# A change to a kernel

A Trainium2 kernel in Tile. Each change is traced through the code before it is run; then its result is given, and at the end why.

## The inputs

From the reference program:

~~~python
D_MODEL = 1024
BATCH = 1
SEQ = 512
DEPTH = 1
GRID_W = 64
CTX_LEN = 256
GLA_HEADS = 4
GLA_DK = 64
GLA_DV = 128
GLA_KEY = GLA_HEADS * GLA_DK
GLA_VAL = GLA_HEADS * GLA_DV
GLA_RANK = 16
GLA_CHUNK = 64
GATE_NORMALIZER = 16.0
POOL_WINDOWS = (2, 4, 8, 16)
POOL_GROUPS = 4
POOL_CH = 128
POOL_WIDTH = POOL_GROUPS * POOL_CH
N_BRANCHES = 2
N_EXPERTS = 16
D_EXPERT = 1024
EC_CAPACITY = 2
EPS = 1e-6
CTX_COLS = (GLA_KEY, GLA_VAL, GLA_RANK, GLA_RANK)
N_CTX_COLS = GLA_KEY + GLA_VAL + 2 * GLA_RANK
ALL_COLS = (N_CTX_COLS, GLA_KEY, GLA_VAL, POOL_WIDTH, N_BRANCHES * D_MODEL)
D_IN = N_CTX_COLS + GLA_KEY + GLA_VAL + POOL_WIDTH + N_BRANCHES * D_MODEL
DEPTH_2 = 2
HEAD_DIM = 64
ROPE_THETA = 10000.0
NORM_EPS = 1e-6
QUERY_BLOCK = 128
N_MEM = 256
SWA_HEADS = 8
SWA_KV_HEADS = 2
SWA_WINDOW = 128
NSA_HEADS = 8
NSA_KV_GROUPS = 2
NSA_CMP_BLOCK = 32
NSA_CMP_STRIDE = 16
NSA_SEL_BLOCK = 64
NSA_N_SEL = 16
NSA_WINDOW = 512
NSA_FORCE_BONUS = 1e4
MLA_HEADS = 8
N_BRANCH = 3
def setup_inputs(seed=0):
    out = dict(first_inputs(seed))
    for name, value in second_inputs(seed + 1).items():
        if name != "x":
            out[name + "_2"] = value
    return out
def setup_inputs(seed=0):
    import zlib
    import numpy as np
    out = dict(_drawn_inputs(seed))
    spreads = {}
    factors = {'ctx': 2.72,
     'c_ctx': 3.761,
     'norm1_g': 6.382,
     'norm2_g': 7.023,
     'b_decay': 6.935,
     'gla_norm_g': 8.0,
     'swa_sinks_2': 5.187,
     'nsa_pe_k_2': 8.0,
     'nsa_pe_v_2': 2.712,
     'mla_q_norm_2': 4.65,
     'mla_kv_norm_2': 2.802,
     'norm_xattn_2': 3.425}
    for name, (base, spread) in spreads.items():
        noise = np.random.default_rng([zlib.crc32(name.encode()), seed]).standard_normal(out[name].shape)
        drawn = base * np.exp(spread * noise) if base else spread * noise
        out[name] = jnp.asarray(drawn.astype(out[name].dtype))
    for name, factor in factors.items():
        out[name] = (out[name] * factor).astype(out[name].dtype)
    return out
~~~

## The kernel

This version passes the check below. Parts that the changes do not touch are left out, as marked.

~~~python
import concourse.bass as bass
import concourse.tile as tile
from concourse import mybir
F32 = mybir.dt.float32
F32R = mybir.dt.float32r
I32 = mybir.dt.int32
U8 = mybir.dt.uint8
AF = mybir.ActivationFunctionType
ALU = mybir.AluOpType
AX = mybir.AxisListType.X
P = 128
T = 512
NT = 4
CT = 256
D = 1024
ND = 8
EPS = 1e-6
NEG = -1e30
class Kern:
# ... lines 20 to 22 left out
    def bank(self, tag, bufs):
        return self.psum.tile([P, 512], F32, tag=tag, name=tag, bufs=bufs)
    def hi_lo(self, src, hi, lo, scale=None):
        nc = self.nc
        if scale is None:
            nc.scalar.copy(hi, src)
            nc.vector.tensor_tensor(lo, src, hi.bitcast(F32), op=ALU.subtract)
        else:
            nc.scalar.activation(hi, src, AF.Copy, scale=scale)
            nc.vector.scalar_tensor_tensor(lo, src, scale, hi.bitcast(F32), op0=ALU.mult, op1=ALU.subtract)
    def wraw(self, src, r0, nk, c0, C):
        raw = self.wp.tile([P, self.WR], F32, tag="wr", name="wr", bufs=self.WRB)
        raw = raw[:, :nk * C].rearrange("p (k c) -> p k c", c=C)
        self.nc.sync.dma_start(raw, src[r0:r0 + nk * P, c0:c0 + C].rearrange("(k p) c -> p k c", p=P))
        return raw
    def wtiles(self, nk, C):
        hi = self.wp.tile([P, self.WR], F32R, tag="wh", name="wh", bufs=self.WHB)
        lo = self.wp.tile([P, self.WR], F32R, tag="wl", name="wl", bufs=self.WHB)
        return tuple(t[:, :nk * C].rearrange("p (k c) -> p k c", c=C) for t in (hi, lo))
    def wload(self, src, r0, nk, c0, C):
        raw = self.wraw(src, r0, nk, c0, C)
        hi, lo = self.wtiles(nk, C)
        self.hi_lo(raw, hi, lo)
        return hi, lo
    def mm3(self, ps, w, x, ks, start=True, stop=True):
        nc = self.nc
        n = len(ks)
        for i, (kw, kx) in enumerate(ks):
# ... lines 51 to 53 left out
    def proj_T(self, ps, w, c, M, x, n0, N, nk, start=True, stop=True, k0=0):
        self.mm3(
            ps,
            tuple((lambda k, t=t: t[:, k, c:c + M]) for t in w),
            tuple((lambda k, t=t: t[:, k, n0:n0 + N]) for t in x),
            [(k, k0 + k) for k in range(nk)], start, stop,
        )
    def proj_tok(self, ps, w, c, C, x, n0, nk, start=True, stop=True, k0=0):
# ... lines 62 to 67 left out
            nc.tensor.matmul(ps, xl, wh, start=False, stop=stop and k == nk - 1)
    def sq_acc(self, acc, src, first, N):
        nc = self.nc
        if first:
            nc.scalar.activation(acc, src, AF.Square)
            return
        sq = self.sp.tile([P, 512], F32, tag="tm", name="sq", bufs=5)
        nc.scalar.activation(sq[:, :N], src, AF.Square)
# ... lines 76 to 90 stand in the diff
        for t in range(nt):
            tm = self.cp.tile([P, D], F32, tag="tm", name="tm", bufs=4)
            nc.scalar.dma_start(tm, src[t * P:(t + 1) * P, :])
            if t == 0:
                tms = []
            tms.append(tm)
        for k in range(ND):
            ps = self.bank("t", 2)
            for t in range(nt):
                nc.tensor.transpose(ps[:, t * P:(t + 1) * P], tms[t][:, k * P:(k + 1) * P], self.ident)
            (nc.scalar.copy if k % 2 else nc.vector.tensor_copy)(dst[:, k], ps[:, :ntok])
    def columns(self, name, parts):
        nc = self.nc
        n = sum(v.shape[0] // P for v in parts)
        rows = self.tmp("rows")[:, :P]
        cols = self.cst.tile([P, n], F32, name=name)
        r, offs = 0, []
        for v in parts:
            m = v.shape[0] // P
            nc.gpsimd.dma_start(rows[r:r + m, :], v.rearrange("(k p) -> k p", p=P))
            offs.append(r)
            r += m
        ps = self.bank(self.pst, 2)
        nc.tensor.transpose(ps[:, :n], rows[:n, :], self.ident[:n, :n])
        nc.vector.tensor_copy(cols, ps[:, :n])
        return cols, offs
    def run(self):
        tc, nc, a = self.tc, self.nc, self.a
        with tc.tile_pool(name="cst", bufs=1) as self.cst:
            cst = self.cst
            self.pst = "t"
            self.xT = cst.tile([P, ND, T], F32, name="xT")
            self.ident = self.const("k_ident")
            self.ones = cst.tile([P, P], F32, name="ones")
            nc.vector.memset(self.ones, 1.0)
            self.block1()
            self.block2()
    def const(self, name, dt=F32, pool=None):
        src = self.a[name]
        t = (pool or self.cst).tile(list(src.shape), dt, name=name)
        self.nc.gpsimd.dma_start(t, src)
        return t
    def block1(self):
        tc, nc, a = self.tc, self.nc, self.a
        self.WR, self.WRB, self.WHB = 1024, 3, 2
        with tc.tile_pool(name="wp1", bufs=1) as self.wp, tc.tile_pool(name="b1", bufs=1) as self.sp, tc.tile_pool(name="dr1", bufs=1, space=bass.MemoryType.DRAM) as self.dram:
            with tc.tile_pool(name="psA", bufs=1, space=bass.MemoryType.PSUM) as self.psum:
# ... lines 138 to 143 left out
        with tc.tile_pool(name="wpm", bufs=1) as self.wp, tc.tile_pool(name="moe", bufs=1) as self.sp:
            self.moe()
    def ada_first(self):
        nc, a, sp = self.nc, self.a, self.sp
        cc = sp.tile([P, 2, ND], F32, name="cc")
        th = sp.tile([P, 2, ND], F32, name="cth")
        for i, n in enumerate(("c", "c_ctx")):
            nc.scalar.activation(th[:, i], self.c1[n], AF.Tanh, scale=0.5)
# ... lines 152 to 156 left out
        for n in range(4):
            ps = self.bank("mm", 3)
            for q in range(4):
                if q % 2:
                    raw = self.wraw(w, q * 256, 2, n * 512, 512)
                else:
                    raw = self.cp.tile([P, 2, 512], F32, tag="aw", name="aw", bufs=3)
                    nc.sync.dma_start(raw, w[q * 256:q * 256 + 256, n * 512:n * 512 + 512].rearrange("(k p) c -> p k c", p=P))
                for i in range(2):
                    k = 2 * q + i
                    nc.tensor.matmul(ps[:2, :], cc[:, :, k], raw[:, i, :], start=k == 0, stop=k == ND - 1)
            nc.vector.tensor_copy(row[:, n * 512:(n + 1) * 512], ps[:2, :])
        ps = self.bank("t", 2)
        for m in range(16):
            nc.tensor.transpose(ps[:, 2 * m:2 * m + 2], row[:, m * P:(m + 1) * P], self.ident[:2, :2])
        ada = self.cst.tile([P, 2, 16], F32, name="ada01")
        b = self.c1["ada_b"][:, 0:16]
        for i in range(2):
            nc.vector.tensor_tensor(ada[:, i], ps[:, 0:32].rearrange("p (m i) -> p i m", i=2)[:, i], b, op=ALU.add)
        for i in range(2):
# ... lines 177 to 191 stand in the diff
                    nc.vector.tensor_scalar(acc, raw[:, i, :], self.cc[:, 0, k:k + 1], None, op0=ALU.mult)
                else:
                    nc.vector.scalar_tensor_tensor(acc, raw[:, i, :], self.cc[:, 0, k:k + 1], acc, op0=ALU.mult, op1=ALU.add)
        ps = self.bank("t", 2)
        for m in range(4):
            nc.tensor.matmul(ps[:, m:m + 1], acc[:, m * P:(m + 1) * P], self.ones[:, 0:1], start=True, stop=True)
        c = slice(4 * n, 4 * n + 4)
        nc.vector.tensor_tensor(self.ada[:, c], ps[:, 0:4], self.c1["ada_b"][:, 16 + 4 * n:20 + 4 * n], op=ALU.add)
        if n == 1:
            self.gt1 = self.ada[:, 0:8]
        if n == 7:
            ada = self.ada
            self.gt1, self.sh2, self.a2, self.gt2 = (ada[:, 8 * i:8 * i + 8] for i in range(4))
            nc.vector.scalar_tensor_tensor(self.a2, self.a2, 1.0, self.c1["norm2_g"], op0=ALU.add, op1=ALU.mult)
    def modulated(self, x, N, a, sh, hi, lo):
        nc, sp = self.nc, self.sp
        acc = sp.tile([P, 512], F32, tag="acc", name="acc", bufs=1)[:, :N]
        for k in range(ND):
            self.sq_acc(acc, x[:, k], k == 0, N)
        r = sp.tile([P, 512], F32, tag="rstd", name="rstd", bufs=1)[:, :N]
        self.rstd(acc, D, N, r)
        for k in range(ND):
            u = sp.tile([P, 512], F32, tag="tm", name="u", bufs=5)[:, :N]
            nc.vector.scalar_tensor_tensor(u, x[:, k], a[:, k:k + 1], r, op0=ALU.mult, op1=ALU.mult)
            nc.scalar.activation(hi[:, k], u, AF.Identity, bias=sh[:, k:k + 1])
            nc.vector.scalar_tensor_tensor(lo[:, k], u, sh[:, k:k + 1], hi[:, k].bitcast(F32), op0=ALU.add, op1=ALU.subtract)
    def mixer1(self):
        tc, nc, a, sp = self.tc, self.nc, self.a, self.sp
        hx = tuple(sp.tile([P, ND, T], F32R, name=f"hx{i}") for i in range(2))
# ... lines 221 to 226 stand in the diff
            kd = [gp.tile([P, T + CT], F32, name=f"kd{h}") for h in range(4)]
            rT = gp.tile([33, T + CT], F32, name="rT")
            nc.vector.memset(rT[32:33, :], 1.0)
            with tc.tile_pool(name="b1c", bufs=1, side="right") as cp:
                self.cp = cp
                x = cp.tile([P, ND, T], F32, name="x")
                cT = cp.tile([P, ND, CT], F32, name="cT")
                hc = tuple(cp.tile([P, ND, CT], F32R, name=f"hc{i}") for i in range(2))
# ... lines 235 to 237 left out
                self.modulated(x, T, ada[:, 0, 8:16], ada[:, 0, 0:8], *hx)
# ... lines 239 to 241 left out
                self.probe("h1", hx[0][:, 0].bitcast(F32))
                both = ((hx, 0, T), (hc, T, CT))
                w = self.wload(W, 0, ND, 768, 32)
                for x, o, N in both:
                    ps = self.bank("mm", 3)
                    self.proj_T(ps[:32, :N], w, 0, 32, x, 0, N, ND)
                    nc.vector.tensor_copy(rT[0:32, o:o + N], ps[:32, :N])
                for b in range(2):
                    w = self.wload(W, 0, ND, b * P, P)
                    for x, o, N in both:
                        ps = self.bank("mm", 3)
                        self.proj_T(ps[:, :N], w, 0, P, x, 0, N, ND)
                        for s in range(2):
                            src = ps[s * 64:s * 64 + 64, :N]
                            nc.scalar.copy(kd[2 * b + s][0:64, o:o + N], src)
                            nc.vector.tensor_copy(kd[2 * b + s][64:128, o:o + N], src)
                for c in range(2):
                    w = [self.wload(W, q * 512, 4, 256 + c * 256, 256) for q in range(2)]
                    for t in range(6):
                        x, n0 = (hx, t * P) if t < 4 else (hc, (t - 4) * P)
                        ps = self.bank("mm", 3)
                        for q in range(2):
                            self.proj_tok(ps[:, :256], w[q], 0, 256, x, n0, 4, start=q == 0, stop=q == 1, k0=4 * q)
                        (nc.scalar.copy if t % 2 else nc.vector.tensor_copy)(vt[:, t, c * 256:c * 256 + 256], ps[:, :256])
            with tc.tile_pool(name="gla", bufs=1) as gp:
                self.gla(gp, hx, kd, vt, rT, og)
                for c in range(ND):
                    for j in range(2):
                        w = self.wload(W, 0, ND, 2080 + j * D + c * P, P)
                        ps = self.bank("mm", 3)
                        self.proj_T(ps, w, 0, P, hx, 0, T, ND)
# ... lines 273 to 314 stand in the diff
        W = a["w_in"][0]
        NC, NX = T // 64, CT // 64
        upb = gp.tile([33, 512], F32, name="upb")
        nc.vector.memset(upb[0:32, :], 0.0)
        for d in range(2):
            nc.gpsimd.dma_start(upb[16 * d:16 * d + 16, 256 * d:256 * d + 256], a["w_decay_up"][0, d])
            nc.gpsimd.dma_start(upb[32:33, 256 * d:256 * d + 256], a["b_decay"][0, d:d + 1])
# ... lines 322 to 324 left out
        for d in range(2):
            nc.vector.tensor_copy(smask[:, d].rearrange("p (t c) -> p t c", c=P), sm[:, d].unsqueeze(1).to_broadcast([P, NT, P]))
        la = gp.tile([P, 6, 512], F32, name="la")
        for t in range(6):
            ps = self.bank("mm", 3)
            nc.tensor.matmul(ps, rT[:, t * P:(t + 1) * P], upb, start=True, stop=True)
            e = gp.tile([P, 512], F32, tag="E", name="e", bufs=2)
            nc.scalar.activation(e, ps, AF.Abs)
            nc.scalar.activation(e, e, AF.Exp, scale=-1.0)
            nc.scalar.activation(e, e, AF.Ln, bias=1.0)
# ... lines 335 to 338 left out
        for h in range(4):
            b, s = divmod(h, 2)
            if s == 0:
                w = self.wload(W, 0, ND, 800 + b * P, P)
                psq = self.bank("mm", 3)
                self.proj_T(psq, w, 0, P, hx, 0, T, ND)
                qs = []
                for s2 in range(2):
                    qd = gp.tile([P, T], F32, tag="qd", name="qd", bufs=2)
                    src = psq[s2 * 64:s2 * 64 + 64, :]
                    nc.scalar.activation(qd[0:64, :], src, AF.Copy, scale=0.125)
                    nc.vector.tensor_scalar(qd[64:128, :], src, 0.125, None, op0=ALU.mult)
                    qs.append(qd)
            qd = qs[s]
            hc = slice(h * P, h * P + P)
# ... lines 354 to 356 left out
            for o, n in ((0, NT), (T, 2)):
                N = n * P
# ... lines 359 to 365 left out
                B, E, M = big("B", 2)[:, :N], big("E", 2)[:, :N], big("M", 2)[:, :N]
                nc.scalar.copy(B, ps[:, :N])
                nc.scalar.activation(E, ps[:, :N], AF.Exp)
                B3, E3, M3 = (x.rearrange("p (n c) -> p n c", c=64) for x in (B, E, M))
                c0 = o // 64
                for d, last in ((0, 63), (1, 0)):
                    r = slice(64 * d, 64 * d + 64)
                    nc.vector.tensor_copy(dec[r, c0:c0 + 2 * n], E3[r, :, last])
                if o == 0:
                    nc.vector.tensor_tensor(q1, qd, E, op=ALU.mult)
                    for d, mid in ((0, 31), (1, 32)):
                        r = slice(64 * d, 64 * d + 64)
                        nc.vector.tensor_tensor(M3[r], B3[r], B3[r, :, mid:mid + 1].to_broadcast([64, 2 * n, 64]), op=ALU.subtract)
                    E = big("E", 2)[:, :N]
                    nc.scalar.activation(E, M, AF.Exp)
                    nc.vector.tensor_tensor(q2, qd, E, op=ALU.mult)
                    E = big("E", 2)[:, :N]
                    nc.scalar.activation(E, M, AF.Exp, scale=-1.0)
                    nc.vector.tensor_tensor(k3, kd[h][:, 0:T], E, op=ALU.mult)
                    M = big("M", 2)[:, :N]
                    M3 = M.rearrange("p (n c) -> p n c", c=64)
                for d, last in ((0, 63), (1, 0)):
                    r = slice(64 * d, 64 * d + 64)
                    nc.vector.tensor_tensor(M3[r], B3[r, :, last:last + 1].to_broadcast([64, 2 * n, 64]), B3[r], op=ALU.subtract)
                E = big("E", 2)[:, :N]
# ... lines 391 to 393 left out
            for g, n in ((0, 4), (4, 2)):
                ps = self.bank("t", 2)
                for i in range(n):
                    nc.tensor.transpose(ps[:, i * P:(i + 1) * P], k4[:, (g + i) * P:(g + i + 1) * P], self.ident)
                (nc.scalar.copy if g else nc.vector.tensor_copy)(
# ... lines 399 to 401 left out
            for t0, n in ((0, 4), (4, 2)):
                for s in range(2):
                    r = slice(64 * s, 64 * s + 64)
# ... lines 405 to 407 left out
                    (nc.scalar.copy if s else nc.vector.tensor_copy)(
                        kv4[:, t0:t0 + n, s], ps[:, :n * P].rearrange("p (n c) -> p n c", c=P))
            S = self.xT[:, 6:8].rearrange("p a (b c) -> p (a b) c", c=P)
            Sc = gp.tile([P, P], F32, tag="Sc", name="Sc", bufs=1)
            def step(dst, src, n, r):
                nc.vector.scalar_tensor_tensor(dst[r], src[r], dec[r, n:n + 1], kv[r, n], op0=ALU.mult, op1=ALU.add)
            seq = []
            for d in range(2):
                r = slice(64 * d, 64 * d + 64)
# ... lines 417 to 419 left out
                one, src = [], kv[:, cn[0]]
                for n in cn[1:-1]:
                    one.append((Sc, src, n, r))
                    src = Sc
                one.append((S[:, xn[0]], src, cn[-1], r))
                for n, m in zip(xn[:-1], xn[1:]):
                    one.append((S[:, m], S[:, n], n, r))
                seq.append(one)
# ... lines 428 to 430 left out
            A = None
            for d in range(2):
                ps = self.bank("s", 2)
                r = slice(64 * d, 64 * d + 64)
                for t in range(NT):
                    tt = slice(t * P, (t + 1) * P)
                    nc.tensor.matmul(ps[:, tt], k3[r, tt], q2[r, tt], start=True, stop=True)
                sc = big("A", 2)
                nc.gpsimd.memset(sc, 0.0)
                nc.vector.copy_predicated(sc, smask[:, d], ps)
                if d:
                    nc.vector.tensor_tensor(A, A, sc, op=ALU.add)
                else:
                    A = sc
            w = self.wload(W, 0, ND, 1056 + h * P, P)
            psg = self.bank("mm", 3)
            self.proj_T(psg, w, 0, P, hx, 0, T, ND)
            th, sg = big("th"), big("sg", 4)
            nc.scalar.activation(th, psg, AF.Tanh, scale=0.5)
            nc.vector.scalar_tensor_tensor(sg, th, 1.0, psg, op0=ALU.add, op1=ALU.mult)
            ps = self.bank("pv", 1)
            for t in range(NT):
                tt = slice(t * P, (t + 1) * P)
# ... lines 454 to 457 left out
            o = big("o")
            nc.vector.tensor_copy(o, ps)
            self.probe(f"o{h}", o)
            acc = sp.tile([P, 512], F32, tag="tm", name="oacc", bufs=5)
            nc.scalar.activation(acc, o, AF.Square)
            r = sp.tile([P, 512], F32, tag="rstd", name="rstd", bufs=1)
            self.rstd(acc, P, T, r)
# ... lines 465 to 476 stand in the diff
                    rows[:, g, t].unsqueeze(2).to_broadcast([P, 8, 64]),
# ... lines 478 to 492 stand in the diff
                for i in range(2):
                    nc.tensor.matmul(ps, ut[i][:, t * P:(t + 1) * P], box[:, t], start=t + i == 0, stop=t == NT - 1 and i == 1)
            m = pp.tile([P, T], F32, tag="pmn", name="pmn", bufs=1)
# ... lines 496 to 502 stand in the diff
            self.mm3(ps, tuple((lambda k, t=t: t[:, 0, :]) for t in wg), ((lambda k: mh[0]), (lambda k: mh[1])), [(0, 0)])
            self.hi_lo(ps, pm[0][:, g], pm[1][:, g], scale=self.c1["pool_scale"][:, g:g + 1])
    def moe(self):
        tc, nc, a, sp = self.tc, self.nc, self.a, self.sp
        E, CAP = 16, 64
        cst = self.cst
        xT = self.xT
        hh = [sp.tile([P, NT, D], F32R, name=f"hh{i}") for i in range(2)]
# ... lines 511 to 516 stand in the diff
            wr = mp.tile([P, ND, E], F32, name="wrt")
# ... lines 518 to 542 stand in the diff
            nc.scalar.activation(aff, aff, AF.Exp)
            nc.vector.reduce_sum(st[:, 1], aff, axis=AX)
            nc.vector.reciprocal(st[:, 1], st[:, 1])
            nc.vector.tensor_tensor(aff, aff, st[:, 1].unsqueeze(2).to_broadcast([P, NT, E]), op=ALU.mult)
            self.probe("aff", aff)
            ps = self.bank("t", 2)
            for t in range(NT):
                nc.tensor.transpose(ps[:E, t * P:(t + 1) * P], aff[:, t, :], self.ident)
            aT = mp.tile([E, T], F32, name="aT")
            nc.vector.tensor_copy(aT, ps[:E, :])
            for i in range(CAP // 8):
                m8 = mp.tile([E, 8], F32, tag="m8", name="m8", bufs=2)
                nc.vector.max(out=m8, in_=aT)
                nc.vector.match_replace(out=aT, in_to_replace=m8, in_values=aT, imm_value=-1.0)
            nc.vector.tensor_scalar(aT, aT, 0.0, None, op0=ALU.is_lt)
            ps = self.bank("t", 2)
            for t in range(NT):
                nc.tensor.transpose(ps[:, t * E:(t + 1) * E], aT[:, t * P:(t + 1) * P], self.ident[:E, :E])
# ... lines 561 to 613 stand in the diff
                    ps = self.bank(tag, 2)
                    for q in range(4):
                        whole_words = q == 3
                        w = self.wraw(src, q * 256, 2, h * 512, 512)
                        if not whole_words:
                            w2 = self.wtiles(2, 512)
                            self.hi_lo(w, *w2)
                        for k in range(2):
                            last = q == 3 and k == 1
                            if whole_words:
                                nc.tensor.matmul(ps, x(2 * q + k).bitcast(F32), w[:, k, :], start=False, stop=last)
                                continue
                            for i in range(2):
                                nc.tensor.matmul(ps, x(2 * q + k), w2[i][:, k, :], start=q + k + i == 0, stop=last and i == 1)
                    pss.append(ps)
                return pss
            def whole(ps, tag):
                b = mp.tile([CAP, 512], F32, tag="half", name="half", bufs=2)
                nc.scalar.copy(b, ps[64:128, :])
                s = mp.tile([CAP, 512], F32, tag=tag, name=tag, bufs=2 if tag == "gs" else 1)
                nc.vector.tensor_tensor(s, ps[0:64, :], b, op=ALU.add)
                return s
            aTs, ys = {}, {}
            def up(e):
                gps = product(a["w_gate_e"][0, e], lambda k: xg[e][:, k, :], "g")
                ups = product(a["w_up_e"][0, e], lambda k: xg[e][:, k, :], "u")
                psT = self.bank("x", 1)
                for h in range(2):
                    g = whole(gps[h], "gs")
                    u = whole(ups[h], "us")
                    th = mp.tile([CAP, 512], F32, tag="th", name="th", bufs=1)
                    nc.scalar.activation(th, g, AF.Tanh, scale=0.5)
                    nc.vector.scalar_tensor_tensor(g, th, 1.0, g, op0=ALU.add, op1=ALU.mult)
                    nc.vector.tensor_tensor(g, g, u, op=ALU.mult)
                    for i in range(4):
                        f = 4 * h + i
                        nc.tensor.transpose(psT[:, f * CAP:(f + 1) * CAP], g[:, i * P:(i + 1) * P], self.ident[:CAP, :CAP])
                t = mp.tile([P, ND, P], F32R, tag="aT", name="aT", bufs=2)
                self.hi_lo(psT.rearrange("p (k s) -> p k s", s=CAP), t[:, :, 0:CAP], t[:, :, CAP:P], scale=0.5)
                aTs[e] = t
            def down(e):
# ... lines 655 to 657 left out
                if s == 0:
                    ys[p] = tuple(mp.tile([P, D], F32R, tag=f"y{i}", name=f"y{i}", bufs=2) for i in range(2))
                r = slice(64 * s, 64 * s + 64)
                for h in range(2):
                    y = whole(yps[h], "gs")
                    c = slice(h * 512, h * 512 + 512)
                    nc.vector.tensor_scalar(y, y, wgt[:, e:e + 1], None, op0=ALU.mult)
                    nc.scalar.copy(ys[p][0][r, c], y)
                    nc.vector.tensor_tensor(ys[p][1][r, c], y, ys[p][0][r, c].bitcast(F32), op=ALU.subtract)
            def scatter(ps_):
                for k in range(ND):
                    ps = self.bank("sc", 1)
                    n = 0
                    for p in ps_:
                        for i in range(2):
                            nc.tensor.matmul(ps, ys[p][i][:, k * P:(k + 1) * P], ohT[:, p, :], start=n == 0, stop=n == 2 * len(ps_) - 1)
                            n += 1
                    nc.vector.scalar_tensor_tensor(xT[:, k], ps, self.gt2[:, k:k + 1], xT[:, k], op0=ALU.mult, op1=ALU.add)
            gather(0)
            for e in range(E + 1):
                if e < E:
# ... lines 679 to 684 stand in the diff
                        scatter([e // 2 - 2, e // 2 - 1])
        self.probe("x2T", xT)
    def unit(self, name, dt=F32R):
        return self.sp.tile([P, 512], dt, tag="un", name=name, bufs=self.NU)
    def tmp(self, name, dt=F32):
        return self.sp.tile([P, 512], dt, tag="tm", name=name, bufs=5)
    def block2(self):
        tc, nc, a = self.tc, self.nc, self.a
        self.WR, self.WRB, self.WHB, self.NU = 1024, 3, 2, 45
        self.pst = "pt"
        with (
            tc.tile_pool(name="cst2", bufs=1) as self.cst,
            tc.tile_pool(name="wp2", bufs=1) as self.wp,
            tc.tile_pool(name="b2", bufs=1) as self.sp,
            tc.tile_pool(name="dr2", bufs=1, space=bass.MemoryType.DRAM) as self.dram,
            tc.tile_pool(name="psD", bufs=1, space=bass.MemoryType.PSUM) as self.psum,
        ):
            self.constants2()
            self.memory()
            xs = [self.xT[:, k] for k in range(ND)]
            r = self.norm_units(xs, None, D)
            for k in range(ND):
                nc.vector.scalar_tensor_tensor(xs[k], xs[k], self.c1["final_norm_g"][:, k:k + 1], r, op0=ALU.mult, op1=ALU.mult)
            self.probe("xb", self.xT)
            for l in range(2):
                self.layer(l)
            self.finish(self.xT, self.cf)
    def constants2(self):
        nc, a, cst = self.nc, self.a, self.cst
# ... lines 714 to 716 left out
        self.g2 = [{n: cols[:, off[l * 6 + i]:] for i, n in enumerate(names)} for l in range(2)]
# ... lines 718 to 721 left out
        self.sink = cst.tile([P, 16], F32, name="sink")
        nc.gpsimd.dma_start(self.sink, a["swa_sinks_2"].rearrange("l h -> (l h)").unsqueeze(0).to_broadcast([P, 16]))
        self.nsink = cst.tile([P, 16], F32, name="nsink")
        nc.vector.tensor_scalar(self.nsink, self.sink, -1.0, None, op0=ALU.mult)
        def rounded(name):
            r = cst.tile([P, 256], F32R, name=name + "r")
            t = self.tmp(name)[:, :256]
# ... lines 729 to 731 left out
        self.identr = cst.tile([P, P], F32R, name="identr")
        nc.vector.tensor_copy(self.identr, self.ident)
        self.mask = rounded("k_mask")
        rot = rounded("k_rot").rearrange("p (n c) -> p n c", c=P)
        self.rot32f = cst.tile([32, 32], F32, name="rot32f")
# ... lines 737 to 739 left out
        pi = self.unit("pos", I32)
        nc.gpsimd.dma_start(pi, a["positions_2"][0:1, :].to_broadcast([P, T]))
# ... lines 742 to 747 left out
        for i in range(2):
# ... lines 749 to 751 left out
            for q, add in ((1, 0.25), (0, 0.0)):
                k = self.tmp("k")
                r = self.tmp("r")
# ... lines 755 to 769 left out
    def norm_units(self, xs, g, n, N=512):
        nc = self.nc
        acc = self.sp.tile([P, 512], F32, tag="acc", name="acc", bufs=1)[:, :N]
# ... lines 773 to 779 left out
        r = self.sp.tile([P, 512], F32, tag="rstd", name="rstd", bufs=1)[:, :N]
# ... lines 781 to 810 left out
    def mmT(self, ps, w, c, M, x, ks, start=True, stop=True, w0=0):
# ... lines 812 to 818 left out
    def block128(self, src, c0, x, nk=ND, tag="mm"):
        w = self.wload(src, 0, nk, c0, P)
        ps = self.bank(tag, 2)
        self.mmT(ps, w, 0, P, x, range(nk))
        return ps
    def rope(self, ps, i, rows=P):
# ... lines 825 to 832 left out
        nc.vector.tensor_tensor(t1, ps, cos, op=ALU.mult)
# ... lines 834 to 852 left out
    def v_stack(self, ps, nt=NT):
# ... lines 854 to 859 left out
        p3 = pt.rearrange("p (t g d) -> p t g d", g=2, d=64)
# ... lines 861 to 867 left out
        return self.sp.tile([P, n], F32, tag=name, name=name, bufs=4)
    def ptile(self, name="p"):
        return self.sp.tile([P, 512], F32, tag="p", name=name, bufs=4)
# ... lines 871 to 880 left out
    def causal(self, passes, v, O, gate=None, start=True, stop=True):
# ... lines 882 to 884 left out
        for u in range(2):
            for t in (2 * u, 2 * u + 1):
                N = (t + 1) * P
# ... lines 888 to 899 left out
            for t in (2 * u, 2 * u + 1):
                N = (t + 1) * P
# ... lines 902 to 916 left out
    def windowed(self, q, k, v, O, h):
# ... lines 918 to 932 left out
        for t in range(NT):
            N = P if t == 0 else 256
# ... lines 935 to 937 left out
        nc.scalar.activation(es, nm, AF.Exp, bias=self.sink[:, h:h + 1])
        nc.vector.tensor_tensor(den, den, es, op=ALU.add)
        nc.vector.reciprocal(rin, den)
        for t in range(NT):
            N = P if t == 0 else 256
# ... lines 943 to 975 left out
    def layer(self, l):
        nc, a, xT, g = self.nc, self.a, self.xT, self.g2[l]
        W = a["w_in_2"][l]
# ... lines 979 to 1025 left out
        def nsa(hd, O):
            gr, hh = divmod(hd, 4)
# ... lines 1028 to 1082 left out
    def branch(self, l, b, gate, o):
        nc, xT = self.nc, self.xT
        W = self.a[("w_br_a_2", "w_br_b_2", "w_br_c_2")[b]][l]
# ... lines 1086 to 1101 left out
    def misc(self, W, h):
        nc = self.nc
        raw = self.wp.tile([P, self.WR], F32, tag="wr", name="wr", bufs=self.WRB)[:, :512].rearrange("p (k c) -> p k c", c=64)
# ... lines 1105 to 1107 left out
        w = self.wp.tile([P, self.WR], F32R, tag="wh", name="wh", bufs=self.WHB).rearrange("p (k c) -> p k c", c=P)
        self.hi_lo(raw, w[:, :, 0:64], w[:, :, 64:128])
        ps = self.bank("mm", 2)
# ... lines 1111 to 1125 left out
        cos, sin, _ = self.rope_t[1]
# ... lines 1127 to 1134 left out
    def compress(self, l, W, h):
# ... lines 1136 to 1142 left out
        for i in range(2):
            ps = self.block128(W, 1280 + i * P, h)
            x = self.sp.tile([P, 528], F32, tag="cx", name="cx", bufs=1)
            for g in range(2):
                src = ps[64 * g:64 * g + 64, :].rearrange("p (m j) -> p j m", j=2)
# ... lines 1148 to 1187 left out
        nc.vector.tensor_tensor(e3, e3, m.unsqueeze(2).to_broadcast([P, 16, 32]), op=ALU.subtract)
# ... lines 1189 to 1194 left out
        nc.vector.tensor_tensor(e3, e3, d.unsqueeze(2).to_broadcast([P, 16, 32]), op=ALU.mult)
        return e
    def mla_heads(self, l, h0, ql, kl, kp, out):
        nc, a = self.nc, self.a
        sc = 96 ** -0.5
        tiles = {h: [self.unit("mq") for _ in range(4)] for h in range(h0, h0 + 4)}
# ... lines 1201 to 1205 left out
        ps = self.bank("mm", 2)
# ... lines 1207 to 1214 left out
        for pp in range(2):
# ... lines 1216 to 1220 left out
        raw = self.wraw(a["mla_w_kv_b_2"][l], 0, 2, h0 * P, 512)
# ... lines 1222 to 1225 left out
        for pp in range(2):
# ... lines 1227 to 1232 left out
        for t in range(NT):
# ... lines 1234 to 1239 left out
            p3 = ps[:, :256].rearrange("p (h d) -> p h d", d=64)
# ... lines 1241 to 1244 left out
    def mem_kv(self, l):
        nc, a, g = self.nc, self.a, self.g2[l]["norm_mem_2"]
        W = a["w_xkv_2"][l]
# ... lines 1248 to 1276 left out
    def cross(self, l, kv):
        nc, a, xT = self.nc, self.a, self.xT
        sc = 128 ** -0.5
# ... lines 1280 to 1322 left out
    def ffn(self, l):
        nc, a, xT = self.nc, self.a, self.xT
        F = 2816
        h = self.norm_units([xT[:, k] for k in range(ND)], self.g2[l]["norm_ffn_2"], D)
        W, Wd = a["w_gate_up_2"][l], a["w_down_2"][l]
# ... lines 1328 to 1348 left out
    def finish(self, x, g):
        nc, sp = self.nc, self.sp
        acc = sp.tile([P, 512], F32, tag="acc", name="acc", bufs=1)
        for k in range(ND):
            self.sq_acc(acc, x[:, k], k == 0, T)
        r = sp.tile([P, 512], F32, tag="rstd", name="rstd", bufs=1)
# ... lines 1355 to 1369 left out
    same = (i[:, None] // 64) == (i[None, :] // 64)
# ... lines 1371 to 1431 left out
~~~

## The check

Each version is built for the chip and then run in the instruction-level simulator with its race detector on. The run must end, and the outputs must be finite and agree with the reference within bounds. A version can fail by a data race, a semaphore race, a deadlock, NaN or inf, wrong values, a read of memory that it has not written, or a refusal by the build. The simulator fills memory that was never written with NaN and refuses most reads of bytes that still belong to an earlier tile. Tile gives a tile its slot at its first write; tiles of one tag take their slots in the order in which the code first writes them, while other ready work may be reordered; a deadlock over slots is found when the kernel is built.

## Change 1, to the kernel above

~~~diff
--- before.py
+++ after.py
@@ -76,15 +76,22 @@
         nc.vector.tensor_tensor(acc, acc, sq[:, :N], op=ALU.add)
     def rstd(self, acc, n, N, dst):
         nc = self.nc
+        nt = N // P
         ps = self.bank(self.pst, 2)
-        nc.tensor.matmul(ps[:, :N], self.ones, acc, start=True, stop=True)
-        v, y, w = (self.tmp("rt")[:, :N] for _ in range(3))
-        nc.vector.tensor_scalar(v, ps[:, :N], 1.0 / n, EPS, op0=ALU.mult, op1=ALU.add)
-        nc.scalar.activation(y, v, AF.Ln)
-        nc.scalar.activation(y, y, AF.Exp, scale=-0.5)
-        nc.vector.tensor_tensor(w, y, y, op=ALU.mult)
-        nc.vector.scalar_tensor_tensor(w, w, -0.5, v, op0=ALU.mult, op1=ALU.mult)
-        nc.vector.scalar_tensor_tensor(dst, w, 1.5, y, op0=ALU.add, op1=ALU.mult)
+        for t in range(nt):
+            nc.tensor.matmul(ps[:, t:t + 1], acc[:, t * P:(t + 1) * P], self.ones[:, 0:1], start=True, stop=True)
+        v, y, w = (self.sp.tile([P, 4], F32, tag="rs", name="rs", bufs=6)[:, :nt] for _ in range(3))
+        nc.vector.tensor_scalar(v, ps[:, :nt], 1.0 / n, EPS, op0=ALU.mult, op1=ALU.add)
+        nc.vector.tensor_scalar(y.bitcast(I32), v.bitcast(I32), 1, None, op0=ALU.logical_shift_right)
+        nc.vector.tensor_scalar(y.bitcast(I32), y.bitcast(I32), -1.0, 1597463007.0, op0=ALU.mult, op1=ALU.add)
+        for _ in range(3):
+            nc.vector.tensor_tensor(w, y, y, op=ALU.mult)
+            nc.vector.scalar_tensor_tensor(w, w, -0.5, v, op0=ALU.mult, op1=ALU.mult)
+            nc.vector.scalar_tensor_tensor(y, w, 1.5, y, op0=ALU.add, op1=ALU.mult)
+        ps = self.bank(self.pst, 2)
+        for t in range(nt):
+            nc.tensor.matmul(ps[:, t * P:(t + 1) * P], y[:, t:t + 1].to_broadcast([P, P]), self.ident, start=True, stop=True)
+        nc.scalar.copy(dst, ps[:, :N])
     def load_T(self, src, ntok, dst):
         nc = self.nc
         nt = ntok // P
@@ -177,15 +184,14 @@
             s = ada[:, i, 8:16]
             nc.vector.scalar_tensor_tensor(s, s, 1.0, self.c1["norm1_g"], op0=ALU.add, op1=ALU.mult)
         return ada
-    def ada_part(self, n, sp):
+    def ada_part(self, n):
         nc = self.nc
         w = self.a["ada_w"][0]
         if n == 0:
             self.ada = self.cst.tile([P, 32], F32, name="ada25")
-        acc = sp.tile([P, 512], F32, tag="adaacc", name="adaacc", bufs=1)
+        acc = self.tmp("adaacc")
         for q in range(4):
-            raw = sp.tile([P, 2, 512], F32, tag="aw", name="aw", bufs=3)
-            nc.sync.dma_start(raw, w[q * 256:q * 256 + 256, 2048 + n * 512:2560 + n * 512].rearrange("(k p) c -> p k c", p=P))
+            raw = self.wraw(w, q * 256, 2, 2048 + n * 512, 512)
             for i in range(2):
                 k = 2 * q + i
                 if k == 0:
@@ -221,6 +227,7 @@
         og = tuple(sp.tile([P, 4, T], F32R, name=f"og{i}") for i in range(2))
         W = a["w_in"][0]
         self.xd = self.dram.tile([ND, P, T], F32, name="xd")
+        self.ud = self.dram.tile([4, P, T], F32, name="ud")
         self.gd = [self.dram.tile([ND, P, T], F32, name=f"gd{j}") for j in range(2)]
         vt = self.xT[:, 0:6]
         with tc.tile_pool(name="gla0", bufs=1) as gp:
@@ -273,42 +280,56 @@
                         g = self.gate_tile()
                         nc.scalar.activation(g, ps, AF.Tanh, scale=0.5)
                         nc.sync.dma_start(self.gd[j][c], g)
+                    if c < 6:
+                        self.ada_part(c)
+                    if c % 2:
+                        w = self.wload(W, 0, ND, 1568 + (c // 2) * P, P)
+                        ps = self.bank("mm", 3)
+                        self.proj_T(ps, w, 0, P, hx, 0, T, ND)
+                        u = self.gate_tile()
+                        nc.scalar.copy(u, ps)
+                        nc.sync.dma_start(self.ud[c // 2], u)
                 self.probe("free_gla", None)
         with tc.tile_pool(name="pm", bufs=1) as mo:
             pm = tuple(mo.tile([P, 4, T], F32R, name=f"pm{i}") for i in range(2))
-            with tc.tile_pool(name="plp", bufs=1, side="right") as pp:
-                self.pool_branch(pp, hx, pm)
             with tc.tile_pool(name="mo", bufs=1) as mo:
+                with tc.tile_pool(name="plp", bufs=1, side="right") as pp:
+                    self.pool_branch(pp, pm)
                 self.mixer1_out(mo, hx, og, pm)
     def gate_tile(self):
         return self.sp.tile([P, T], F32, tag="gate", name="gate", bufs=3)
     def mixer1_out(self, sp, hx, og, pm):
         nc, a = self.nc, self.a
+        r2 = self.cst.tile([P, T], F32, name="r2")
+        y0 = sp.tile([P, ND, T], F32, name="y0")
         y = tuple(sp.tile([P, ND, T], F32R, name=f"y{i}") for i in range(2))
-        for c in range(ND):
-            if c % 2 == 0:
-                self.ada_part(c // 2, sp)
-            ys = []
-            for j, (ww, src) in enumerate((("w_gla_proj", og), ("w_pool_proj", pm))):
+        for j, (ww, src) in enumerate((("w_gla_proj", og), ("w_pool_proj", pm))):
+            for c in range(ND):
+                if j == 0 and c in (2, 5):
+                    self.ada_part(6 + c // 5)
                 g = self.gate_tile()
                 nc.sync.dma_start(g, self.gd[j][c])
                 w = self.wload(a[ww][0], 0, 4, c * P, P)
                 ps = self.bank("mm", 3)
                 self.proj_T(ps, w, 0, P, src, 0, T, 4)
-                yt = sp.tile([P, T], F32, tag="yt", name="yt", bufs=3)
-                nc.vector.scalar_tensor_tensor(yt, g, 1.0, ps, op0=ALU.add, op1=ALU.mult)
-                ys.append(yt)
-            nc.vector.tensor_tensor(ys[0], ys[0], ys[1], op=ALU.add)
-            self.hi_lo(ys[0], y[0][:, c], y[1][:, c], scale=0.5)
+                if j == 0:
+                    nc.vector.scalar_tensor_tensor(y0[:, c], g, 1.0, ps, op0=ALU.add, op1=ALU.mult)
+                    continue
+                t = self.tmp("yt")
+                nc.vector.scalar_tensor_tensor(t, g, 1.0, ps, op0=ALU.add, op1=ALU.mult)
+                nc.gpsimd.tensor_tensor(t, t, y0[:, c], op=ALU.add)
+                self.hi_lo(t, y[0][:, c], y[1][:, c], scale=0.5)
+        acc = self.sp.tile([P, 512], F32, tag="acc", name="acc", bufs=1)
         for j in range(ND):
-            if j % 2 == 0:
-                self.ada_part(4 + j // 2, sp)
             w = self.wload(a["w_out"][0], 0, ND, j * P, P)
             ps = self.bank("mm", 3)
             self.proj_T(ps, w, 0, P, y, 0, T, ND)
             t = self.tmp("xo")
             nc.sync.dma_start(t, self.xd[j])
             nc.vector.scalar_tensor_tensor(self.xT[:, j], ps, self.gt1[:, j:j + 1], t, op0=ALU.mult, op1=ALU.add)
+            self.sq_acc(acc, self.xT[:, j], j == 0, T)
+        self.rstd(acc, D, T, r2)
+        self.r2 = r2
         self.probe("x1T", self.xT)
     def gla(self, gp, hx, kd, vt, rT, og):
         nc, a, sp = self.nc, self.a, self.sp
@@ -465,12 +486,11 @@
             nc.vector.scalar_tensor_tensor(o, o, self.c1["gla_norm_g"][:, 0:1], r, op0=ALU.mult, op1=ALU.mult)
             nc.vector.tensor_tensor(o, o, sg, op=ALU.mult)
             self.hi_lo(o, og[0][:, h], og[1][:, h], scale=0.5)
-    def pool_branch(self, pp, hx, pm):
+    def pool_branch(self, pp, pm):
         nc, a = self.nc, self.a
-        W = a["w_in"][0]
         rows, cols = self.const("k_prow", pool=pp), self.const("k_pcol", pool=pp)
         for g in range(4):
-            box = pp.tile([P, NT, T], F32R, tag="box", name="box", bufs=1)
+            box = pp.tile([P, NT, T], F32R, tag="box", name="box", bufs=2)
             for t in range(NT):
                 nc.gpsimd.tensor_tensor(
                     box[:, t].rearrange("p (r c) -> p r c", c=64),
@@ -478,15 +498,12 @@
                     cols[:, g].unsqueeze(1).to_broadcast([P, 8, 64]), op=ALU.mult)
             icnt = pp.tile([P, T], F32, tag="icnt", name="icnt", bufs=2)
             nc.gpsimd.dma_start(icnt, a["k_icnt"][g:g + 1, :].to_broadcast([P, T]))
-            w = self.wload(W, 0, ND, 1568 + g * P, P)
-            ps = self.bank("mm", 3)
-            self.proj_T(ps, w, 0, P, hx, 0, T, ND)
             u = pp.tile([P, T], F32, tag="u0", name="u0", bufs=2)
-            nc.scalar.copy(u, ps)
+            nc.sync.dma_start(u, self.ud[g])
             pt = self.bank("t", 2)
             for t in range(NT):
                 nc.tensor.transpose(pt[:, t * P:(t + 1) * P], u[:, t * P:(t + 1) * P], self.ident)
-            ut = [pp.tile([P, T], F32R, tag=f"ut{i}", name="ut", bufs=1) for i in range(2)]
+            ut = [pp.tile([P, T], F32R, tag=f"ut{i}", name="ut", bufs=2) for i in range(2)]
             self.hi_lo(pt, *ut)
             ps = self.bank("s", 2)
             for t in range(NT):
@@ -496,7 +513,7 @@
             nc.vector.tensor_tensor(m, ps, icnt, op=ALU.mult)
             nc.vector.tensor_tensor(m, m, u, op=ALU.subtract)
             self.probe(f"pool{g}", m)
-            mh = [pp.tile([P, T], F32R, tag=f"mh{i}", name="mh", bufs=1) for i in range(2)]
+            mh = [pp.tile([P, T], F32R, tag=f"mh{i}", name="mh", bufs=2) for i in range(2)]
             self.hi_lo(m, *mh)
             wg = self.wload(a["pool_w"][0, g], 0, 1, 0, P)
             ps = self.bank("mm", 3)
@@ -511,6 +528,7 @@
         oh = sp.tile([P, NT, E * CAP], F32R, name="oh")
         ohT = sp.tile([P, E // 2, T], F32R, name="ohT")
         wgt = sp.tile([CAP, E], F32, name="wgt")
+        aff = sp.tile([P, NT, E], F32, name="aff")
         with tc.tile_pool(name="moe0", bufs=1) as mp, tc.tile_pool(name="psB", bufs=1, space=bass.MemoryType.PSUM) as self.psum:
             self.sp = sp = mp
             h2 = mp.tile([P, ND, T], F32, name="h2")
@@ -518,25 +536,28 @@
             nc.gpsimd.dma_start(wr, a["w_router"][0].rearrange("(k p) e -> p k e", p=P))
             iota = self.const("k_iota", pool=mp)
             sut = self.const("k_sut", pool=mp)
-            acc = sp.tile([P, 512], F32, tag="acc", name="acc", bufs=1)
+            wr2 = mp.tile([P, ND, E], F32, name="wr2")
+            nc.vector.tensor_tensor(wr2, wr, self.a2.unsqueeze(2).to_broadcast([P, ND, E]), op=ALU.mult)
+            psr = self.bank("mm", 2)
             for k in range(ND):
-                self.sq_acc(acc, xT[:, k], k == 0, T)
-            r = sp.tile([P, 512], F32, tag="rstd", name="rstd", bufs=1)
-            self.rstd(acc, D, T, r)
-            psr = self.bank("mm", 3)
+                nc.tensor.matmul(psr[:E, :], wr2[:, k, :], xT[:, k], start=k == 0, stop=k == ND - 1)
+            psc = self.bank("mm", 2)
             for k in range(ND):
-                u = sp.tile([P, 512], F32, tag="tm", name="u", bufs=5)
-                nc.vector.scalar_tensor_tensor(u, xT[:, k], self.a2[:, k:k + 1], r, op0=ALU.mult, op1=ALU.mult)
+                nc.tensor.matmul(psc[:E, 0:1], wr[:, k, :], self.sh2[:, k:k + 1], start=k == 0, stop=k == ND - 1)
+            lgc = mp.tile([E, 1], F32, name="lgc")
+            nc.vector.tensor_copy(lgc, psc[:E, 0:1])
+            lg = mp.tile([E, T], F32, name="lg")
+            nc.vector.tensor_tensor(lg, psr[:E, :], self.r2[:E, :], op=ALU.mult)
+            nc.vector.tensor_scalar(lg, lg, lgc, None, op0=ALU.add)
+            for k in range(ND):
+                u = self.tmp("u")
+                nc.vector.scalar_tensor_tensor(u, xT[:, k], self.a2[:, k:k + 1], self.r2, op0=ALU.mult, op1=ALU.mult)
                 nc.scalar.activation(h2[:, k], u, AF.Identity, bias=self.sh2[:, k:k + 1])
-                nc.tensor.matmul(psr[:E, :], wr[:, k, :], h2[:, k], start=k == 0, stop=k == ND - 1)
             self.probe("h2T", h2)
-            lg = mp.tile([E, T], F32, name="lg")
-            nc.vector.tensor_copy(lg, psr[:E, :])
             ps = self.bank("t", 2)
             for t in range(NT):
                 nc.tensor.transpose(ps[:, t * E:(t + 1) * E], lg[:, t * P:(t + 1) * P], self.ident[:E, :E])
             s3 = ps[:, :NT * E].rearrange("p (t e) -> p t e", e=E)
-            aff = mp.tile([P, NT, E], F32, name="aff")
             st = mp.tile([P, 2, NT], F32, name="affst")
             nc.vector.reduce_max(st[:, 0], s3, axis=AX)
             nc.vector.tensor_tensor(aff, s3, st[:, 0].unsqueeze(2).to_broadcast([P, NT, E]), op=ALU.subtract)
@@ -561,53 +582,63 @@
             mk = mp.tile([P, NT, E], F32, name="mk")
             nc.vector.tensor_copy(mk, ps[:, :NT * E].rearrange("p (t e) -> p t e", e=E))
             ps = self.bank("t", 2)
-            for t in range(NT):
-                c = slice(t * E, (t + 1) * E)
-                for u in range(t):
-                    nc.tensor.matmul(ps[:, c], self.ones, mk[:, u, :], start=u == 0, stop=False)
-                nc.tensor.matmul(ps[:, c], sut, mk[:, t, :], start=t == 0, stop=True)
+            mf = mk.rearrange("p t e -> p (t e)")
+            nc.tensor.matmul(ps[:, 0:64], sut, mf, start=True, stop=True)
+            nc.tensor.matmul(ps[:, 64:128], self.ones, mf, start=True, stop=True)
+            tot = mp.tile([P, NT, E], F32, name="tot")
+            nc.vector.tensor_copy(tot, ps[:, 64:128].rearrange("p (t e) -> p t e", e=E))
             slot = mp.tile([P, NT, E], F32, name="slot")
-            nc.vector.scalar_tensor_tensor(slot, ps[:, :NT * E].rearrange("p (t e) -> p t e", e=E), 1.0, mk, op0=ALU.add, op1=ALU.mult)
-            for t in range(NT):
-                nc.vector.tensor_tensor(
-                    oh[:, t].rearrange("p (e s) -> p e s", s=CAP),
-                    iota.unsqueeze(1).to_broadcast([P, E, CAP]),
-                    slot[:, t].unsqueeze(2).to_broadcast([P, E, CAP]), op=ALU.is_equal)
+            nc.vector.tensor_scalar(slot, ps[:, 0:64].rearrange("p (t e) -> p t e", e=E), 1.0, None, op0=ALU.add)
+            for t in range(1, NT):
+                nc.vector.tensor_tensor(slot[:, t:NT], slot[:, t:NT], tot[:, t - 1:t].to_broadcast([P, NT - t, E]), op=ALU.add)
+            nc.vector.tensor_tensor(slot, slot, mk, op=ALU.mult)
+            for g in range(4):
+                for t in range(NT):
+                    nc.vector.tensor_tensor(
+                        oh[:, t, g * 256:(g + 1) * 256].rearrange("p (e s) -> p e s", s=CAP),
+                        iota.unsqueeze(1).to_broadcast([P, 4, CAP]),
+                        slot[:, t, 4 * g:4 * g + 4].unsqueeze(2).to_broadcast([P, 4, CAP]), op=ALU.is_equal)
             self.probe("oh", oh.bitcast(F32))
-            for t in range(NT):
-                for q in range(2):
+            for q in range(2):
+                for t in range(NT):
                     ps = self.bank("s", 2)
                     for i in range(4):
                         k = 4 * q + i
                         nc.tensor.transpose(ps[:, i * P:(i + 1) * P], h2[:, k, t * P:(t + 1) * P], self.ident)
                     c = slice(q * 512, q * 512 + 512)
                     self.hi_lo(ps, hh[0][:, t, c], hh[1][:, t, c])
-            for p in range(E // 2):
-                ps = self.bank("s", 2)
-                for t in range(NT):
-                    nc.tensor.transpose(ps[:, t * P:(t + 1) * P], oh[:, t, p * P:(p + 1) * P].bitcast(F32), self.ident)
-                (nc.scalar.copy if p % 2 else nc.vector.tensor_copy)(ohT[:, p], ps)
-            ps = self.bank("t", 2)
-            for e in range(E):
-                for t in range(NT):
-                    nc.tensor.matmul(ps[:CAP, e:e + 1], oh[:, t, e * CAP:(e + 1) * CAP].bitcast(F32), aff[:, t, e:e + 1],
-                                     start=t == 0, stop=t == NT - 1)
-            nc.vector.tensor_copy(wgt, ps[:CAP, :E])
         with tc.tile_pool(name="moe1", bufs=1) as mp, tc.tile_pool(name="psC", bufs=1, space=bass.MemoryType.PSUM) as self.psum:
             xg = {}
             def gather(g):
-                t4 = [mp.tile([P, ND, P], F32R, tag="xg", name="xg", bufs=6) for _ in range(4)]
+                t4 = [mp.tile([P, 2, ND, P], F32R, tag="xg", name="xg", bufs=3) for _ in range(2)]
                 for k in range(ND):
+                    ps = self.bank("x", 1)
                     for i in range(2):
-                        ps = self.bank("x", 1)
                         for t in range(NT):
-                            nc.tensor.matmul(ps[:, :256], hh[i][:, t, k * P:(k + 1) * P], oh[:, t, g * 256:(g + 1) * 256],
+                            nc.tensor.matmul(ps[:, i * 256:(i + 1) * 256], hh[i][:, t, k * P:(k + 1) * P], oh[:, t, g * 256:(g + 1) * 256],
                                              start=t == 0, stop=t == NT - 1)
-                        for j in range(4):
+                    for i in range(2):
+                        for j in range(2):
                             (nc.scalar.copy if i else nc.vector.tensor_copy)(
-                                t4[j][:, k, i * CAP:(i + 1) * CAP], ps[:, j * CAP:(j + 1) * CAP])
+                                t4[j][:, :, k, i * CAP:(i + 1) * CAP],
+                                ps[:, i * 256 + j * P:i * 256 + (j + 1) * P].rearrange("p (e s) -> p e s", s=CAP))
                 for j in range(4):
-                    xg[4 * g + j] = t4[j]
+                    xg[4 * g + j] = t4[j // 2][:, j % 2]
+            def slots():
+                for p in range(E // 2):
+                    ps = self.bank("sc", 1)
+                    for t in range(NT):
+                        nc.tensor.transpose(ps[:, t * P:(t + 1) * P], oh[:, t, p * P:(p + 1) * P].bitcast(F32), self.ident)
+                    (nc.scalar.copy if p % 2 else nc.vector.tensor_copy)(ohT[:, p], ps)
+                ps = self.bank("sc", 1)
+                for p in range(E // 2):
+                    for t in range(NT):
+                        nc.tensor.matmul(ps[:, 2 * p:2 * p + 2], oh[:, t, p * P:(p + 1) * P].bitcast(F32), aff[:, t, 2 * p:2 * p + 2],
+                                         start=t == 0, stop=t == NT - 1)
+                p3 = ps[:, 0:E].rearrange("p (q s) -> p q s", s=2)
+                w3 = wgt.rearrange("p (q s) -> p q s", s=2)
+                for s in range(2):
+                    nc.vector.tensor_copy(w3[:, :, s], p3[64 * s:64 * s + 64, :, s])
             def product(src, x, tag):
                 pss = []
                 for h in range(2):
@@ -679,6 +710,8 @@
                     if e % 4 == 2 and e + 2 < E:
                         gather(e // 4 + 1)
                     up(e)
+                    if e == 0:
+                        slots()
                 if e:
                     down(e - 1)
                     if e % 4 == 0:
~~~

### Trace

1. Hunks in diff order.
- `rstd`: column sums into `ps[:, t:t+1]`, small tiles of tag "rs" (6 bufs), a shift-and-subtract seed, three Newton rounds, then a second bank of `self.pst` and a broadcast matmul.
- `ada_part`: accumulator from tag "tm", weights through `wraw` (tag "wr").
- `mixer1`: DRAM tile `ud`; `ada_part(0..5)` and the pool projection move into the gate loop; "plp" now opens inside "mo".
- `mixer1_out`: `r2` in `cst`, `y0` in "mo", j loop outermost, GpSimd add, squares and `rstd` at the end.
- `pool_branch`: reads `ud`; box, ut and mh get 2 bufs.
- `moe`: `aff` moves out to pool "moe"; router from `wr2` and `r2`; new slot counting; `slots()`; paired `xg` tiles, 3 bufs; `slots()` after `up(0)`.

2. `rstd` values. For T=512, nt=4; `acc[:, t*128:(t+1)*128]` is stationary and `ones[:, 0:1]` moving, so column t holds each token's sum on its own partition. For N=256, nt=2. Does each `start=True` hurt the earlier columns? The Trainium skill's PSUM page says it clears bits, not data, and no column accumulates twice. The broadcast matmul gives out[m,n] = sum_k y[k]*ident[k,n] = y[n], the row form needed in `dst`.

3. The seed. The shift by 1 runs on raw bits; the next instruction computes 1597463007 - bits in fp32, with a rounding step of 64 to 128. Does that spoil y? It moves the seed by about 1e-5 relative, far below the seed's own error, and three rounds of y*(1.5-0.5*v*y*y) remove both. v is at least EPS and positive. Six "rs" slots cover three live tiles. The second `ps` follows the last read of the first, so two "t" slots suffice.

4. `ada_part` indices. The gate loop gives n=0..5; in `mixer1_out` c=2 gives 6+0=6 and c=5 gives 6+1=7. Columns run from 2048 to 6143. `gt1` exists from n=1 and all four slices from n=7, before the first `self.gt1` read in the w_out loop. Each `raw` [P,2,512] is 1024 words, the size of "wr"; it is read before three further loads need its slot.

5. `ud`. c=1,3,5,7 write ud[0..3] from columns 1568, 1696, 1824, 1952, matching the old g=0..3. `u` is a gate tile copied from `ps`, then stored by DMA. `pool_branch` reads ud[g] through a tracked DRAM tile. Is any ud[g] unwritten? All four come before it. GpSimd's new `t + y0` touches SBUF only, and `y0[:, c]` was written in the j=0 pass for every c.

6. Router. wr2 = wr*a2, so psr*r2 plus wr^T sh2 equals wr^T h2. `lgc` is [16,1], a pointer scalar on the 16 partitions of `lg`. Tag "mm" has 2 bufs for psr and psc. `r2` lives in `cst`, so it survives the closing of b1.

7. Slots. `sut` times mf fills columns 0..63 and `ones` times mf 64..127 of one bank; the second start leaves the first data. At t=1 slot[:,1:4] gains tot[0], at t=2 slot[:,2:4] gains tot[1], at t=3 slot[:,3:4] gains tot[2]: a running total. The multiply by mk keeps zero for unselected tokens.

8. Gather. ps holds i=0 in 0..255 and i=1 in 256..511, each group finished before the next begins. Pair tile j//2, expert j%2 reads back correctly. Can three bufs block? At e=2 two new pairs need slots: one is free and one belongs to experts 0,1, whose last read is in up(1). At e=6 pairs (2,3) and (4,5) are finished. This closes. In `slots()`, rows 0..63 of column 2p and rows 64..127 of column 2p+1 are the wanted weights, read as `p3[64s:64s+64, :, s]`; `wgt` and `ohT` precede down(0).

9. Space. The old code closed "plp" before "mo" opened; the new code holds "mo" open around it. Are both, with everything below, within about 208 KiB per partition, the usable figure on the Trainium skill's SBUF page?
- b1: hx 32,768; og 16,384; tm 10,240; acc 2,048; rstd 2,048; gate 6,144; rs 192 padded. Together 69,824.
- wp1: wr 12,288; wh and wl 16,384. Together 28,672.
- "pm": 16,384.
- "mo": y0 16,384; y 32,768. Together 49,152.
- "plp": box 16,384; icnt 4,096; u0 4,096; ut 8,192; pmn 2,048; mh 8,192. Together 43,008, without rows and cols.
- cst: xT 16,384; ident and ones 1,024; r2 2,048. Together 19,456, without the small constants.
Sum: 69,824 + 28,672 + 16,384 + 49,152 + 43,008 + 19,456 = 226,496 bytes. That is about 13,700 above about 212,800.

10. Could y0 and y take no room while "plp" is open, since their `tile()` calls come after it closes? `cst` bears on this: `ada25` and `r2` are requested from it with later pools already open above it, so a pool appears to be laid out for all its tiles, late ones included. On that reading "mo" takes its 49,152 bytes for the whole scope, and "plp" on the right side must be disjoint from it. With the old order the larger of the two counted, not the sum: plp 26,624 and mo 53,248 with aw, adaacc and yt, so about 184,900 bytes without r2, which fits. Only an allocator that places each tile at its call would escape, and no printed line shows one.

11. Weighing. The arithmetic, the indices, the PSUM groups and the slot order in steps 2 to 8 all close. The space sum of step 9 exceeds the limit by more than 13 KB with small tiles uncounted, and it would be met at build, before any simulated instruction. The remaining doubt is how the builder charges a pool whose tiles are requested late. The forecast is a build refusal for lack of SBUF space.

Verdict before the run: the build refuses it (chance of passing: 35 in 100).

### Result

The version deadlocked.

~~~text
DeadlockException: Deadlock detected!
Tile y0_2976 (needed by I-3225, InstActivation from kernel.py::31) is waiting for a slot of tag 'y0' (without tag= or offset=, a tile's tag is its name) of pool 'mo' (bufs=1); all of that tag's slots are held by y0_2975.
Tile yt_3352 (needed by I-3353, InstTensorScalarPtr from kernel.py::319) is waiting for a slot of tag 'tm' of pool 'b1' (bufs=5); all of that tag's slots are held by yt_3222, yt_3248, yt_3274, yt_3300, yt_3326.
Tile wh_3484 (needed by I-3486, InstTensorCopy from kernel.py::28) is waiting for a slot of tag 'wh' (without tag= or offset=, a tile's tag is its name) of pool 'wp1' (bufs=2); all of that tag's slots are held by wh_3412, wh_3447.
Tile wr_3593 (needed by I-3594, InstDMACopy from kernel.py::36) is waiting for a slot of tag 'wr' (without tag= or offset=, a tile's tag is its name) of pool 'wp1' (bufs=3); all of that tag's slots are held by wr_3482, wr_3519, wr_3556.
If the tiles on a line above must be live at the same time, raise bufs= for their tag or give some of them another tag.
  line 1461, in kernel: with tile.TileContext(nc, schedule_with_timeline_sim=True) as tc:
~~~

## Trying a fix

Pool 'mo' has one slot of tag 'y0', held by y0_2975, while y0_2976 waits for it. Without tag= or offset=, a tile's tag defaults to its name. Change 1 adds `y0 = sp.tile([P, ND, T], F32, name="y0")` beside `name=f"y{i}"`, which for i=0 is also "y0". Both fall on one tag of one buffer. `y0_2975` is written in the j=0 pass and read by the GpSimd add for every c of the j=1 pass; each yt keeps one of the five 'tm' slots until `hi_lo` has read it, so `hi_lo` must write `y[0][:, 0]` at c=0 of that pass before the reads of c=5 to c=7 can run. The slot is never free. The five yt tiles of tag 'tm', then wh and wr, queue behind that write. The added line set it off. The repair can give the partial sums their own tag; renaming the new tile does this and leaves the older pair alone.

~~~diff
--- before.py
+++ after.py
@@ -302,5 +302,5 @@
         nc, a = self.nc, self.a
         r2 = self.cst.tile([P, T], F32, name="r2")
-        y0 = sp.tile([P, ND, T], F32, name="y0")
+        y0 = sp.tile([P, ND, T], F32, name="ysum")
         y = tuple(sp.tile([P, ND, T], F32R, name=f"y{i}") for i in range(2))
         for j, (ww, src) in enumerate((("w_gla_proj", og), ("w_pool_proj", pm))):
~~~

With its own tag the partial sum and both halves of `y` live together, so the first `hi_lo` can write and the yt, wh and wr chains drain. The new risk is space: pool "mo" grows by 16,384 bytes, from 32,768 to 49,152. The trace's sum of 226,496 already counted three such tiles, whereas the run that reached scheduling had two. If "plp" and "mo" are charged together, space may run out; if tiles take room only while live, it should fit. Chance of passing: 66 in 100.

The patched version was refused by the build.

~~~text
ValueError: Not enough space for pool "plp" with 43.5 kb per partition, max_allocated=0 in MemoryType.SB. There was 27.90625 kb per partition left
  Pool allocated at kernel.py:296
  line 1462, in kernel: Kern(tc, aps, out).run()
  line 126, in run: with tc.tile_pool(name="cst", bufs=1) as self.cst:
~~~

### A second try, on top of the first

The first fault is gone; a space shortage now shows. Pool "plp" needs 43.5 kb with 27.90625 kb left, so 15.59375 kb are missing. Step 9 named this fault: change 1 opens "plp" inside "mo", and the three tiles of "mo" (`ysum`, `y0`, `y1`) hold 3 x 16 = 48 kb throughout. Without "mo" there are 75.90625 kb at that point, enough for either pool, not for 91.5 kb. The repair can stop charging both at once. Closing "plp" before "mo" opens does so and keeps every second buffer that the change gave to box, ut and mh. Cutting those buffers to one frees 8 + 4 + 4 = 16 kb, barely enough, and would undo three lines. No `mo` tile is used in `pool_branch`, so the nesting serves no value.

~~~diff
--- before.py
+++ after.py
@@ -293,7 +293,7 @@
         with tc.tile_pool(name="pm", bufs=1) as mo:
             pm = tuple(mo.tile([P, 4, T], F32R, name=f"pm{i}") for i in range(2))
+            with tc.tile_pool(name="plp", bufs=1, side="right") as pp:
+                self.pool_branch(pp, pm)
             with tc.tile_pool(name="mo", bufs=1) as mo:
-                with tc.tile_pool(name="plp", bufs=1, side="right") as pp:
-                    self.pool_branch(pp, pm)
                 self.mixer1_out(mo, hx, og, pm)
     def gate_tile(self):
~~~

With 75.90625 kb free, "plp" at 43.5 kb and then "mo" at 48 kb each fit. They now overlap by 15.59375 kb if placed at opposite ends; Tile makes the later writes wait for the earlier uses, and `pool_branch` needs nothing from "mo", so no cycle arises. The remaining risks are the 2 kb of `r2` kept in "cst" through `block2`, whose pools are partly left out, and numerical or race faults not yet run. Chance of passing: 82 in 100.

The patched version passed the check.

The pass confirms the two edits together: no slot deadlock, and "plp" fits. The patched version was not run on a chip. It cures both faults for the check and gives up the nesting, so "plp" and "mo" may share bytes that the nesting kept apart, with waits between them. The nesting had that one use, which the second try denied. Keeping the nesting and cutting box, ut and mh to one buffer was another place. The pass shows too that `r2` in "cst" left room in `block2`.

## Why change 1 failed

Two SBUF tiles cannot both be live under one tag that has one buffer, and a tile without tag= or offset= takes its name as its tag, as the first message states. In the kernel before the change, the first member of the pair was the one tile of pool "mo" with that name, so the name could do no harm.

The second rule is that a pool takes room for the buffers of all its tags, those first used late included, for as long as it is open, so nested SBUF pools must fit together even where no tile of the outer one is in use. Before the change "plp" closed first, and the larger of the two pools decided.

On a chip. The build stops while the instructions are being ordered, so no program exists and nothing reaches a chip.

The trace in hindsight. Step 1 listed "`y0` in "mo"" and step 9 counted "y0 16,384; y 32,768" as three separate tiles. The formatted name was never expanded, though the two lines stand together, and no step followed the slots of pool "mo". Step 11's statement that the slot order closes left that pool out. Expanding the name and asking which tiles live through the j=1 pass would have shown the deadlock.

Step 9's sum, and with it step 11's forecast of a refusal for space, was false of the version that was run: with the two names on one tag, the sum is 226,496 - 16,384 = 210,112 bytes, below about 212,800. In that version "mo" is smaller by 16 kb, so the 27.90625 kb of the second message would have been 43.90625 kb, just enough for the 43.5 kb of "plp". Giving the accumulator its own tag brought the refusal that step 11 forecast, and bore out step 10's reading of the layout. Step 9's excess of about 13,700 bytes was low against the missing 15,968, because it left out small tiles: 1,536 bytes in "plp", where it put rows and cols aside, and 768 bytes elsewhere.

The old pool totals of step 10 stand: 53,248 for "mo" and, without rows and cols, 26,624 for "plp". Its overall figure of about 184,900 is slightly low: without "rs" and r2, the terms are 69,632 + 28,672 + 16,384 + 53,248 + 17,408 = 185,344, which still fits.

To carry over. When a change adds an untagged tile to a Tile pool, expand every formatted name in that pool and check that no tag, or name that serves as one, has more tiles live together than it has buffers; then add up the pools that are open together with that tile counted.
